# A change to a kernel

A Trainium2 kernel in Tile for eight cores. Each change is traced through the code before it is run; then its result is given, and at the end why.

## The inputs

From the reference program:

~~~python
D_MODEL = 1024
BATCH = 1
SEQ = 1024
DEPTH = 2
GRID_W = 64
CTX_LEN = 256
MIX_WIDTH = D_MODEL
N_MIXERS = 4
GROUP_WIDTH = MIX_WIDTH // N_MIXERS
HEAD_DIM = 64
RWKV_HEADS = GROUP_WIDTH // HEAD_DIM
DECAY_LORA = 64
ICLR_LORA = 64
GATE_LORA = 128
READ_COLS = GATE_LORA + GROUP_WIDTH
STATE_COLS = 2 * GROUP_WIDTH + 2 * DECAY_LORA + 2 * ICLR_LORA
RWKV_COLS = READ_COLS + STATE_COLS
POOL_WINDOWS = (2, 4, 8, 16)
POOL_GROUP_DIM = GROUP_WIDTH // len(POOL_WINDOWS)
FOURIER_GROUPS = 4
FOURIER_GROUP_DIM = GROUP_WIDTH // FOURIER_GROUPS
CONV_WIDTH = 31
N_IN = RWKV_COLS + GROUP_WIDTH + GROUP_WIDTH + 2 * GROUP_WIDTH
D_FF = -(-8 * D_MODEL // (3 * 256)) * 256
RMS_EPS = 1e-6
GN_EPS = 64e-5
LN_EPS = 1e-5
POS_BASE = 10000.0
kernel_name = 'hybrid_rwkv7_pool_fnet_conformer_dit'
~~~

The reference program's inputs, by name, type and shape, before any split over the cores:

~~~text
x: bfloat16 [1, 1024, 1024]
c: bfloat16 [1, 1024]
ctx: bfloat16 [1, 256, 1024]
c_ctx: bfloat16 [1024]
w_mod: bfloat16 [2, 1024, 6144]
b_mod: bfloat16 [2, 6144]
norm1_g: bfloat16 [2, 1024]
norm2_g: bfloat16 [2, 1024]
w_in: bfloat16 [2, 1024, 2176]
w_out: bfloat16 [2, 1024, 1024]
rwkv_mu_prev: bfloat16 [2, 1152]
rwkv_mu_next: bfloat16 [2, 1152]
rwkv_w0: bfloat16 [2, 2, 256]
rwkv_w2: bfloat16 [2, 2, 64, 256]
rwkv_a0: bfloat16 [2, 2, 256]
rwkv_a2: bfloat16 [2, 2, 64, 256]
rwkv_g2: bfloat16 [2, 128, 256]
rwkv_k_k: bfloat16 [2, 256]
rwkv_k_a: bfloat16 [2, 256]
rwkv_r_k: bfloat16 [2, 4, 64]
rwkv_gn_w: bfloat16 [2, 256]
rwkv_gn_b: bfloat16 [2, 256]
pool_w: bfloat16 [2, 4, 64, 64]
pool_scale: bfloat16 [2, 256]
fourier_w: bfloat16 [2, 256, 256]
conv_dw_w: bfloat16 [2, 31, 256]
conv_dw_b: bfloat16 [2, 256]
conv_ln_g: bfloat16 [2, 256]
conv_ln_b: bfloat16 [2, 256]
conv_pw: bfloat16 [2, 256, 256]
ffn_w_in: bfloat16 [2, 1024, 5632]
ffn_w_out: bfloat16 [2, 2816, 1024]
final_norm_g: bfloat16 [1024]
~~~

## The kernel

This version passes the check below. Parts that the changes do not touch are left out, as marked.

~~~python
import math
import numpy as np
import ml_dtypes
import concourse.bass as bass
import concourse.tile as tile
from concourse import mybir
BF = mybir.dt.bfloat16
F32 = mybir.dt.float32
I32 = mybir.dt.int32
A = mybir.AluOpType
AF = mybir.ActivationFunctionType
AX = mybir.AxisListType.X
PSUM = bass.MemoryType.PSUM
GROUP = [list(range(8))]
ALL = ("core_a", "core_b", "hbm")
HEAD = ("core_a", "core_b")
NPBF = ml_dtypes.bfloat16
CDEC = math.exp(-0.5) * 0.5
def input_shard_spec():
    return {
        "x": (None, ALL, None),
        "ctx": (None, ALL, None),
# ... lines 23 to 31 left out
class Pack:
    def __init__(self, lead):
        self.lead, self.cols, self.n = lead, {}, 0
        self.parts = []
    def add(self, name, arr):
        arr = np.asarray(arr, dtype=np.float64)
        self.cols[name] = (self.n, arr.shape[-1])
        self.n += arr.shape[-1]
        self.parts.append(arr)
    def array(self, dt):
        return np.ascontiguousarray(np.concatenate(self.parts, axis=-1).astype(dt))
def make_consts():
# ... lines 44 to 52 left out
    cen = np.eye(64) - 1 / 64
# ... lines 54 to 69 left out
    before = np.stack([i[:, None] < i[None], i[:, None] > i[None]])
    eq = np.stack([eye, eye]).astype(bool)
    after = before.transpose(0, 2, 1)
# ... lines 73 to 83 left out
    dp.add("p", after & blk(16))
    cp = Pack((8,))
    t = np.arange(1024)
    full = 2 * np.pi * (np.outer(t, t) % 1024) / 1024
    tc_ = np.arange(256)
    fullc = 2 * np.pi * (np.outer(tc_, tc_) % 256) / 256
    sl = lambda f, n: np.stack([f[:, n * s:n * s + n].reshape(8, n, n).transpose(1, 0, 2).reshape(n, 8 * n) for s in range(8)])
    pad = lambda z: np.concatenate([z, np.zeros((8, 96, z.shape[2]))], 1)
    cp.add("ctx", sl(np.cos(full) / 32, 128))
    cp.add("stx", sl(-np.sin(full) / 32, 128))
    cp.add("ctc", pad(sl(np.cos(fullc) / 16, 32)))
    cp.add("stc", pad(sl(-np.sin(fullc) / 16, 32)))
    fp = Pack((8,))
    omega = 1.0 / (10000.0 ** (np.arange(256, dtype=np.float32) / np.float32(256)))
    enc = lambda p: np.concatenate([np.sin(p[:, None] * omega), np.cos(p[:, None] * omega)], 1)
    er = enc(np.arange(16).astype(np.float32))
    fp.add("posr", np.stack([er[2 * s:2 * s + 2].T.reshape(4, 128, 2).transpose(1, 0, 2).reshape(128, 8) for s in range(8)]))
    inv = np.zeros((8, 128, 2, 192))
    for s in range(8):
        for j in range(2):
# ... lines 104 to 116 left out
    def __init__(self, nc, t):
        self.nc, self.t, self.seen = nc, t, set()
    def mm(self, out, lhsT, rhs, key=0):
        first = key not in self.seen
        self.seen.add(key)
        if first:
            self.nc.tensor.matmul(out, lhsT, rhs, start=True, stop=True)
        else:
            self.nc.tensor.matmul(out, lhsT, rhs, start=False, stop=True, skip_group_check=True)
class Weights:
    def __init__(self, nc, pool, bufs):
        self.nc, self.pool, self.bufs = nc, pool, bufs
        self.units, self.tiles, self.issued, self.used = [], [], 0, 0
    def add(self, shape, loads):
        self.units.append((shape, loads))
    def issue(self, upto):
        while self.issued < min(upto, len(self.units)):
            shape, loads = self.units[self.issued]
            flat = self.pool.tile([128, 4096], BF, tag="w", bufs=self.bufs, name="w%d" % self.issued)
            n = int(np.prod(shape))
            v = flat[:, 0:n].rearrange("p (k n) -> p k n", k=shape[0])
            for dst, src in loads:
                self.nc.sync.dma_start(out=dst(v), in_=src)
            self.tiles.append(v)
            self.issued += 1
    def fill(self, hold=0, limit=10 ** 9):
        self.issue(min(self.used + self.bufs - hold, limit))
    def next(self):
        self.used += 1
        assert self.used <= self.issued
        return self.tiles[self.used - 1]
DBG = None
class Done(Exception):
    pass
def kernel(tc, ins, outs):
    nc = tc.nc
    with tc.tile_pool(name="sb", bufs=1) as sb, tc.tile_pool(name="ps", bufs=1, space=PSUM) as pp:
        try:
            body(tc, nc, ins, outs, sb, pp)
        except Done:
            pass
def body(tc, nc, ins, outs, sb, pp):
    V, S, T, P = nc.vector, nc.scalar, nc.tensor, nc.gpsimd
    cm, dp, cp, fp, fc = make_consts()
    def dbg(name, ap):
        if DBG != name:
            return
        n = ap.free_size() if hasattr(ap, "free_size") else int(np.prod(ap.shape[1:]))
        p = ap.shape[0]
        tmp = sb.tile([128, 4096], BF, tag="w", bufs=8, name="dbg")[:, 0:n]
        V.memset(tmp[:], 0.0)
        o = tmp[0:p, :]
        if len(ap.shape) == 3:
            o = o.rearrange("p (a b) -> p a b", a=ap.shape[1])
        if len(ap.shape) == 4:
            o = o.rearrange("p (a b c) -> p a b c", a=ap.shape[1], b=ap.shape[2])
        V.tensor_copy(o, ap)
        nc.sync.dma_start(out=outs[0][:, 0:n], in_=tmp[:])
        raise Done()
    def tl(shape, dt=BF, tag=None, bufs=1):
        return sb.tile(shape, dt, tag=tag, name=tag, bufs=bufs)
    def bank(tag="ps", dt=F32):
        t = pp.tile([128, 512 if dt == F32 else 1024], dt, tag=tag, name=tag, bufs=3 if tag == "acc" else 5)
        return Bank(nc, t)
    pid = nc.partition_id()
    dd = pid % 2
    hh = pid // 2
    cmt = tl([128, cm.n], tag="cm")
    cmd = nc.inline_tensor(cm.array(NPBF), name="c_cm")
    nc.sync.dma_start(out=cmt[:, 0:128], in_=cmd[:, 0:128])
    ccr = tl([16, 128], tag="ccr")
    nc.sync.dma_start(out=ccr[0:8, :], in_=ins["c"][0].rearrange("(a b) -> a b", a=8))
    nc.sync.dma_start(out=ccr[8:16, :], in_=ins["c_ctx"].rearrange("(a b) -> a b", a=8))
    ws = Weights(nc, sb, 8)
    full = lambda v: v
    kp = lambda a: a.rearrange("(k p) n -> p k n", p=128)
    def add_mod(l):
        for u in range(2):
            ws.add((8, 384), [(full, kp(ins["w_mod"][l, :, 384 * u:384 * u + 384]))])
    def add_win(l):
        for o, n in ((128, 512), (640, 512), (0, 128), (1152, 512), (1664, 512)):
            ws.add((8, n), [(full, kp(ins["w_in"][l, :, o:o + n]))])
    def add_rest(l):
        for u in range(2):
            ws.add((8, 512), [(full, kp(ins["w_out"][l, :, 512 * u:512 * u + 512]))])
        for u in range(11):
            ws.add((8, 512), [
                ((lambda v: v[:, :, 0:256]), kp(ins["ffn_w_in"][l, :, 256 * u:256 * u + 256])),
                ((lambda v: v[:, :, 256:512]), kp(ins["ffn_w_in"][l, :, 2816 + 256 * u:2816 + 256 * u + 256]))])
        for u in range(6):
            n = min(4, 22 - 4 * u)
            ws.add((n, 1024), [(full, kp(ins["ffn_w_out"][l, 512 * u:512 * u + 128 * n, :]))])
# ... lines 209 to 213 left out
    LIM = len(ws.units)
# ... lines 215 to 236 left out
    for w, name in enumerate(("rwkv_mu_prev", "rwkv_mu_next")):
        for half in range(2):
            nc.sync.dma_start(out=murow[36 * w:36 * w + 36, 64 * half:64 * half + 64], in_=ins[name].rearrange("l (a b) -> (l a) b", a=18))
    nc.sync.dma_start(out=crow[0:62, :, :], in_=ins["conv_dw_w"].rearrange("l t (j c) -> (t j) l c", j=2))
    nc.sync.dma_start(out=cmt[:, 128:], in_=cmd[:, 128:])
    dpt = tl([128, dp.n], tag="dp")
    cpt = tl([128, cp.n], tag="cp")
    def late_loads():
        nc.sync.dma_start(out=dpt[:], in_=nc.inline_tensor(dp.array(NPBF), name="c_dp")[bass.ds(dd, 1)].rearrange("o p n -> (o p) n"))
        nc.sync.dma_start(out=cpt[:], in_=nc.inline_tensor(cp.array(NPBF), name="c_cp")[bass.ds(pid, 1)].rearrange("o p n -> (o p) n"))
    scr = tl([1, 4], tag="scr")
    def fence(ap):
        nc.sync.dma_start(out=scr[0:1, 0:2], in_=ap)
    def pick(pack, t):
        def get(name):
            o, n = pack.cols[name]
            return t[:, o:o + n]
        return get
    CM, DP, CP, FP, FC = pick(cm, cmt), pick(dp, dpt), pick(cp, cpt), pick(fp, fpt), pick(fc, fct)
    ident, ones, identf = CM("ident"), CM("ones"), FC("identf")
    h = tl([128, 8, 160], F32, tag="h")
    xp = bank(dt=BF)
    xpv = xp.t[:].rearrange("p (k t) -> p k t", k=8)
    for k in range(8):
# ... lines 261 to 280 left out
    vec = tl([128, 2, 86], F32, tag="vec")
# ... lines 282 to 291 left out
    modp = []
    def modulation(l):
        mb = bank()
        for u in range(2):
            w = ws.next()
            for j in range(3):
                jj = 3 * u + j
                for k in range(8):
                    mb.mm(mb.t[:, 2 * jj:2 * jj + 2], w[:, k, 128 * j:128 * j + 128], cs[:, k, :])
        ms = tl([128, 12], F32, tag="ms", bufs=2)
        V.tensor_copy(ms[:], mb.t[:, 0:12])
        md = tl([128, 8, 12], F32, tag="md%d" % l)
        with tc.collective(replica_groups=GROUP, shared_outs=[md[:]], sems=1) as cc:
            (r1,) = cc.sems
            inc = cc.remote_dma_broadcast_einops(md[:], ms[:], remote_sem=r1, repeat="R p f -> S p R f")
            cc.wait_inc(r1, inc, acquire=[md[:]])
        mp = tl([128, 48, 2], F32, tag="mp%d" % l)
        V.tensor_tensor(mp[:], md[:].rearrange("p r (j c) -> p (r j) c", c=2),
                        vec[:, l, 0:48].unsqueeze(2).broadcast_to([128, 48, 2]), A.add)
        for k, g in ((1, 48), (4, 56)):
            V.scalar_tensor_tensor(mp[:, 8 * k:8 * k + 8, :], mp[:, 8 * k:8 * k + 8, :], 1.0,
                                   vec[:, l, g:g + 8].unsqueeze(2).broadcast_to([128, 8, 2]), A.add, A.mult)
        V.tensor_scalar(mp[:, 40:48, :], mp[:, 40:48, :], 0.5, None, A.mult)
        modp.append(mp)
        dbg("mp%d" % l, mp[:])
    modulation(0)
    fence(modp[0][0:1, 0, 0:1].bitcast(BF))
    ws.issue(5)
    late_loads()
    ws.issue(7)
    m3 = tl([128, 2, 4, 3], F32, tag="m3")
    V.memset(m3[:], 0.0)
    def musel(dst, lo, idx):
        src = muv[lo:lo + 64, :, bass.ds(idx, 1)] if not isinstance(idx, int) else muv[lo:lo + 64, :, idx:idx + 1]
        for l in range(2):
            V.tensor_copy(m3[lo:lo + 64, l, dst, 0:3:2].unsqueeze(2), src[:, l:4:2, :])
    musel(0, 0, 2 + hh)
    musel(0, 64, 6 + hh)
# ... lines 330 to 340 left out
    def newton(m, n, tag):
        y = tl([128, n], F32, tag=tag + "y", bufs=2)
        t = tl([128, n], F32, tag=tag + "t", bufs=2)
        V.tensor_scalar(t[:].bitcast(I32), m.bitcast(I32), 1, -1, A.logical_shift_right, A.bitwise_xor)
        mg = magic[:, 0:1].broadcast_to([128, n])
        V.tensor_tensor(y[:].bitcast(I32), t[:].bitcast(I32), mg, A.add)
        for _ in range(2):
            V.tensor_tensor(t[:], y[:], y[:], A.mult)
            V.scalar_tensor_tensor(t[:], t[:], -0.5, m, A.mult, A.mult)
            V.scalar_tensor_tensor(y[:], t[:], 1.5, y[:], A.add, A.mult)
        return y
    def rstd(sqs, col, n, eps, tag="rs"):
        b = bank()
        for i, s in enumerate(sqs):
            c = col(i)
            b.mm(b.t[:, c[1]:c[1] + n], s[:, 0:128], c[0])
            b.mm(b.t[:, c[2]:c[2] + n], s[:, 32:160], c[0])
        tot = max(col(i)[2] for i in range(len(sqs))) + n
        m = tl([128, tot], F32, tag=tag + "m", bufs=2)
        V.tensor_scalar(m[:], b.t[:, 0:tot], eps, None, A.add)
        return newton(m[:], tot, tag)
    def norm(mod, l, which, nt, out):
# ... lines 363 to 370 left out
        for a in range(4):
            V.tensor_tensor(hn[:, 2 * a:2 * a + 2, 0:nt], h[:, 2 * a:2 * a + 2, 0:nt],
                            b.t[:, 0:nt].unsqueeze(1).broadcast_to([128, 2, nt]), A.mult)
            for k in (2 * a, 2 * a + 1):
                sh, sc = 8 * which + k, 8 * which + 8 + k
                S.activation(out[:, k, 0:128], hn[:, k, 0:128], AF.Identity, bias=mod[:, sh, 0:1], scale=mod[:, sc, 0:1])
                if nt > 128:
                    P.tensor_scalar(out[:, k, 128:160], hn[:, k, 128:160], mod[:, sc, 1:2], mod[:, sh, 1:2], A.mult, A.add)
    seq = tl([128, 3, 1284], tag="seq")
    for c, n in ((0, 1), (257, 2), (1283, 1)):
        V.memset(seq[:, :, c:c + n], 0.0)
    uh = tl([128, 5, 224], tag="uh")
    V.memset(uh[:], 0.0)
    edo = tl([128, 10, 320], tag="edo")
    V.memset(edo[:, 0:10:9, :], 0.0)
    d0 = tl([128, 3, 192], tag="d0")
    P.memset(d0[:], 0.0)
# ... lines 388 to 393 left out
    bdp = tl([128, 2, 128], tag="bdp")
# ... lines 395 to 404 left out
    pw = tl([128, 2, 256], tag="pw")
    g2 = tl([128, 256], tag="g2")
    bc = tl([128, 3, 64], tag="bc")
    dl = tl([128, 3, 128], tag="dl")
    dgl = tl([128, 3, 128], tag="dgl")
    cw = []
    gfo = tl([128, 2, 512], tag="gfo")
    def prep(l):
        q = nc.sync
        q.dma_start(out=bdl[0:64, 0:64], in_=ins["rwkv_w2"][l, 0])
        q.dma_start(out=bdl[64:128, 64:128], in_=ins["rwkv_a2"][l, 0])
        q.dma_start(out=wa0[0:1, 0:64], in_=ins["rwkv_w0"][l])
        q.dma_start(out=wa0[0:1, 64:128], in_=ins["rwkv_a0"][l])
        for g in range(2):
            o = 64 * g
            q.dma_start(out=bdp[o:o + 64, :, o:o + 64], in_=ins["pool_w"][l, g:4:2].rearrange("g c d -> c g d"))
        q.dma_start(out=wf[:], in_=kp(ins["fourier_w"][l]))
        q.dma_start(out=pw[:], in_=kp(ins["conv_pw"][l]))
        q.dma_start(out=g2[:], in_=ins["rwkv_g2"][l])
        q.dma_start(out=bc[:, 0, :], in_=ins["rwkv_k_a"][l:l + 1, :].broadcast_to([128, 64]))
        q.dma_start(out=bc[:, 1, :], in_=ins["rwkv_r_k"][l].broadcast_to([128, 64]))
        V.tensor_scalar(bc[:, 0, :], bc[:, 0, :], -0.5, None, A.mult)
        V.tensor_scalar(bc[:, 2, :], bc[:, 0, :], 1.0, None, A.add)
        lo, hi = slice(0, 64), slice(64, 128)
        def diag(out, p, n, coef):
            w = n.stop - n.start
            V.tensor_tensor(out, ident[p, n].unsqueeze(1).broadcast_to([p.stop - p.start, 3, w]),
                            coef.unsqueeze(2).broadcast_to([p.stop - p.start, 3, w]), A.mult)
        m3k = tl([128, 3], F32, tag="m3k", bufs=2)
        V.tensor_scalar(m3k[hi, :], m3[hi, l, 0, :], vec[hi, l, 84:85], None, A.mult)
        diag(d0[lo, :, 0:64], lo, lo, m3[lo, l, 0, :])
        diag(d0[hi, :, 64:128], hi, hi, m3k[hi, :])
        diag(d0[hi, :, 128:192], hi, hi, m3[hi, l, 0, :])
        diag(dv[lo], lo, lo, m3[lo, l, 2, :])
        al = slice(0, 128)
        diag(dl[:], al, al, m3[:, l, 1, :])
        diag(dgl[:], al, al, m3[:, l, 3, :])
        cw.clear()
        cf = cvec[:, l, :]
        for c, tag in enumerate(("ta", "tta", "tb", "ttb", "px", "pb", "qb")):
            n = min(10, 62 - 10 * c)
            ct = tl([128, 10, 128], tag=tag)
            P.tensor_tensor(ct[:, 0:n], ident.unsqueeze(1).broadcast_to([128, n, 128]),
                            cf[:, 10 * c:10 * c + n].unsqueeze(2).broadcast_to([128, n, 128]), A.mult)
            cw.extend(ct[:, i, :] for i in range(n))
        for k in range(2):
            b = bank()
            b.mm(b.t[:, 0:256], CM("cd"), wf[:, k, :])
            b.mm(b.t[:, 256:512], CM("sd"), wf[:, k, :])
            S.activation(gfo[:, k, :], b.t[:], AF.Copy)
    prep(0)
    acc_rng = ((0, 3), (3, 6), (6, 8))
    SEG = ((1, 0, 2), (259, 2, 6), (259 + 512, 6, 10))
    tilecol = lambda i: 1 + 128 * i if i < 2 else 259 + 128 * (i - 2)
    for l in range(2):
        last = l == 1
        nt = 128 if last else 160
# ... lines 462 to 465 left out
        sbuf = tl([128, 8, 3, 160], tag="xt")
# ... lines 467 to 495 left out
        with tc.collective(replica_groups=GROUP, shared_outs=[seq[:]], sems=1) as cc:
# ... lines 497 to 499 left out
            i2 = cc.remote_dma_broadcast_einops(seq[:, :, 1:257].rearrange("p b (r t) -> p b r t", r=8), sbuf[:, :, :, 128:160],
                                                remote_sem=r1, rearrange="R p S b t -> S p b R t")
            cc.wait_inc(r1, i1 + i2, acquire=[seq[:]])
        dbg("seq%d" % l, seq[:])
        def uput(j, psum):
            S.activation(uh[:, j, 16:144], psum[:, 0:128], AF.Copy)
            if not last:
                V.tensor_copy(uh[:, j, 176:208], psum[:, 128:160])
# ... lines 508 to 513 left out
        uf = tl([128, 2, 160], tag="uf")
        for m in range(4):
# ... lines 516 to 518 left out
            if m < 2:
                uput(1 + m, b.t)
            else:
                S.activation(uf[:, m - 2, 0:nt], b.t[:, 0:nt], AF.Copy)
        w = ws.next()
        for j in range(2):
            ba, bb = bank(), bank()
            for k in range(8):
                bb.mm(bb.t[:, 0:nt], w[:, k, 256 + 128 * j:256 + 128 * j + 128], hm[:, k, 0:nt])
            for k in range(8):
                ba.mm(ba.t[:, 0:nt], w[:, k, 128 * j:128 * j + 128], hm[:, k, 0:nt])
            th = tl([128, 160], F32, tag="th", bufs=2)
            S.activation(th[:, 0:nt], bb.t[:, 0:nt], AF.Tanh, scale=0.5)
            V.scalar_tensor_tensor(uh[:, 3 + j, 16:144], th[:, 0:128], 1.0, ba.t[:, 0:128], A.add, A.mult)
            if not last:
                V.scalar_tensor_tensor(uh[:, 3 + j, 176:208], th[:, 128:160], 1.0, ba.t[:, 128:160], A.add, A.mult)
        ed = tl([128, 5, 64], tag="ed")
        V.tensor_copy(ed[:, :, 0:32].rearrange("p j (a b) -> p j a b", a=2),
                      uh[:, :, 16:240 - 16].rearrange("p j (a b) -> p j a b", b=16)[:, :, 0:8:7, :])
        V.tensor_copy(ed[:, :, 32:64], uh[:, :, 176:208])
        with tc.collective(replica_groups=GROUP, shared_outs=[edo[:]], sems=1) as cc:
            (r1,) = cc.sems
            i1 = cc.remote_dma_broadcast_einops(edo[:, 1:9, :], ed[:].rearrange("p j t -> p (j t)"), remote_sem=r1, repeat="R p f -> S p R f")
            cc.wait_inc(r1, i1, acquire=[edo[:]])
        lf = edo[:, bass.ds(pid, 1), :].rearrange("p o (j s e t) -> p (o j) s e t", j=5, s=2, e=2)
        rt = edo[:, bass.ds(pid + 2, 1), :].rearrange("p o (j s e t) -> p (o j) s e t", j=5, s=2, e=2)
        for s, (o, n) in enumerate(((0, 128), (160, 32))):
            V.tensor_copy(uh[:, :, o:o + 16], lf[:, :, s, 1, :])
            V.tensor_copy(uh[:, :, o + 16 + n:o + 32 + n], rt[:, :, s, 0, :])
        dbg("uh%d" % l, uh[:])
        pq = tl([128, 512], tag="ke")
        pqc = tl([32, 512], tag="be")
        b = bank()
        for k in range(2):
            b.mm(b.t[:], uf[:, k, 0:128], gfo[:, k, :])
        S.activation(pq[:], b.t[:], AF.Copy)
        if not last:
            b = bank()
            for k in range(2):
                b.mm(b.t[0:32, :], uf[:, k, 128:160], gfo[:, k, :])
            V.tensor_copy(pqc[:], b.t[0:32, :])
        pqa = tl([128, 8, 512], tag="rm")
        pqca = tl([32, 8, 512], tag="xt")
        with tc.collective(replica_groups=GROUP, shared_outs=[pqa[:]] + ([] if last else [pqca[:]]), sems=1) as cc:
            (r1,) = cc.sems
            i1 = cc.remote_dma_broadcast_einops(pqa[:], pq[:], remote_sem=r1, repeat="R p f -> S p R f")
            if not last:
                i1 = i1 + cc.remote_dma_broadcast_einops(pqca[:], pqc[:], remote_sem=r1, repeat="R p f -> S p R f")
            cc.wait_inc(r1, i1, acquire=[pqa[:]] + ([] if last else [pqca[:]]))
        fence(pqa[0:1, 0, 0:2])
        if l == 0:
            ws.fill()
            modulation(1)
        ws.fill()
        ycat = tl([128, 8, 160], tag="ycat")
        nx = 128 if last else 192
        segs = ((0, 0, 128),) if last else ((0, 0, 128), (160, 128, 32))
        b = bank()
        for t in range(3):
            b.mm(b.t[:, 0:nx], dgl[:, t, :], uh[:, 0, 15 + t:15 + t + nx])
        sg = tl([128, 192], tag="sg")
        S.activation(sg[:, 0:nx], b.t[:, 0:nx], AF.Tanh, scale=0.5)
        V.tensor_scalar(sg[:, 0:nx], sg[:, 0:nx], 0.5, 0.5, A.mult, A.add)
        gate = tl([128, 2, 160], tag="gate")
        b = bank()
        for j in range(2):
            for (o, c, n) in segs:
                b.mm(b.t[:, 160 * j + c:160 * j + c + n], g2[:, 128 * j:128 * j + 128], sg[:, o:o + n])
        bview = lambda b: b.t[:, 0:320].rearrange("p (j t) -> p j t", j=2)[:, :, 0:nt]
        S.activation(gate[:, :, 0:nt], bview(b), AF.Copy)
        b = bank()
        taps = [[(0, "d22"), (-1, "d12"), (1, "d12"), (-2, "d01"), (2, "d01")],
                [(t, "d22") for t in range(-3, 4)] + [(-4, "d12"), (4, "d12")] +
                [(t, "d02") for t in (-7, -6, -5, 5, 6, 7)] + [(-8, "d01"), (8, "d01")]]
        for j in range(2):
            for t, name in taps[j]:
                b.mm(b.t[:, 192 * j:192 * j + nx], CM(name), uh[:, 1 + j, 16 + t:16 + t + nx])
        pt = tl([128, 2, 192], F32, tag="cen")
        pd = tl([128, 2, 192], tag="nn")
        V.tensor_tensor(pt[:, :, 0:nx], b.t[:, 0:384].rearrange("p (j t) -> p j t", j=2)[:, :, 0:nx],
                        FP("invc").rearrange("p (j t) -> p j t", j=2)[:, :, 0:nx], A.mult)
        V.tensor_tensor(pd[:, :, 0:nx], pt[:, :, 0:nx], uh[:, 1:3, 16:16 + nx], A.subtract)
        b = bank()
        for j in range(2):
            for (o, c, n) in segs:
                b.mm(b.t[:, 160 * j + c:160 * j + c + n], bdp[:, j, :], pd[:, j, o:o + n])
        for j in range(2):
            V.tensor_scalar(ycat[:, 2 + j, 0:nt], b.t[:, 160 * j:160 * j + nt], vec[:, l, 68 + j:69 + j], None, A.mult)
        b = bank()
        for j in range(2):
            for t in range(31):
                b.mm(b.t[:, 192 * j:192 * j + nx], cw[2 * t + j], uh[:, 3 + j, 1 + t:1 + t + nx])
        hc = tl([128, 2, 160], tag="hc")
        for j in range(2):
            for (o, c, n) in segs:
                S.activation(hc[:, j, c:c + n], b.t[:, 192 * j + o:192 * j + o + n], AF.Identity, bias=vec[:, l, 70 + j:71 + j])
        b = bank()
        for j in range(2):
            for k in range(2):
                b.mm(b.t[:, 160 * j:160 * j + nt], CM("lnc") if j == k else CM("lno"), hc[:, k, 0:nt])
        csq = tl([128, 2, 160], tag="csq", bufs=2)
        if last:
            V.memset(csq[:, :, 128:160], 0.0)
        S.activation(csq[:, :, 0:nt], bview(b), AF.Square)
        y = rstd([csq[:, j, :] for j in range(2)], lambda i: (CM("o256"), 0, 1), 1, 1e-5, tag="rl")
        b2 = bank()
        b2.mm(b2.t[:, 0:128], y[:, 0:1].broadcast_to([128, 128]), identf)
        if not last:
            b2.mm(b2.t[:, 128:160], y[:, 1:2].broadcast_to([128, 128]), identf[:, 96:128])
        cen = tl([128, 2, 160], F32, tag="cen")
        S.activation(cen[:, :, 0:nt], bview(b), AF.Copy)
        V.tensor_tensor(cen[:, :, 0:nt], cen[:, :, 0:nt], b2.t[:, 0:nt].unsqueeze(1).broadcast_to([128, 2, nt]), A.mult)
        for j in range(2):
            V.tensor_scalar(cen[:, j, 0:nt], cen[:, j, 0:nt], vec[:, l, 72 + j:73 + j], vec[:, l, 74 + j:75 + j], A.mult, A.add)
        thc = tl([128, 2, 160], F32, tag="bon2")
        S.activation(thc[:, :, 0:nt], cen[:, :, 0:nt], AF.Tanh, scale=0.5)
        sc = tl([128, 2, 160], tag="sc")
        V.scalar_tensor_tensor(sc[:, :, 0:nt], thc[:, :, 0:nt], 1.0, cen[:, :, 0:nt], A.add, A.mult)
        b = bank()
        for j in range(2):
            for k in range(2):
                b.mm(b.t[:, 160 * j:160 * j + nt], pw[:, k, 128 * j:128 * j + 128], sc[:, k, 0:nt])
        S.activation(ycat[:, 6:8, 0:nt], bview(b), AF.Copy, scale=0.5)
        b = bank()
        for j in range(2):
            for r in range(8):
                for w, name in enumerate(("ctx", "stx")):
                    b.mm(b.t[:, 160 * j:160 * j + 128], pqa[:, r, 256 * w + 128 * j:256 * w + 128 * j + 128], CP(name)[:, 128 * r:128 * r + 128])
        V.tensor_copy(ycat[:, 4:6, 0:128], b.t[:, 0:320].rearrange("p (j t) -> p j t", j=2)[:, :, 0:128])
        if not last:
            b = bank()
            for j in range(2):
                for r in range(8):
                    for w, name in enumerate(("ctc", "stc")):
                        b.mm(b.t[:, 32 * j:32 * j + 32], pqca[:, r, 256 * w + 128 * j:256 * w + 128 * j + 128], CP(name)[0:32, 32 * r:32 * r + 32])
            V.tensor_copy(ycat[:, 4:6, 128:160], b.t[:, 0:64].rearrange("p (j t) -> p j t", j=2))
        dbg("ycat%d" % l, ycat[:, 2:8, 0:nt])
        rkv = tl([128, 10, 4, 64], tag="rkv")
        for i in range(0, 10, 2):
            b = bank()
# ... lines 659 to 667 left out
        for c, i0, i1 in SEG:
# ... lines 669 to 677 left out
        for i0, i1 in ((0, 4), (4, 8), (8, 10)):
# ... lines 679 to 724 left out
        be = tl([128, 10, 64], tag="be")
        V.tensor_tensor(be[:], b0[:], e[:, 3], A.mult)
        ke = tl([128, 10, 64], tag="ke")
        V.tensor_tensor(ke[:], kd[:], e[:, 3], A.mult)
        bon = tl([128, 10, 64], tag="bon")
        pr = tl([128, 10, 64], tag="pr")
# ... lines 731 to 733 left out
        V.tensor_reduce(coef[:], pr[:], AX, A.add)
        V.tensor_tensor(bon[:], vv, coef[:].unsqueeze(2).broadcast_to([128, 10, 64]), A.mult)
        dbg("tm%d" % l, tm[:].rearrange("p a i c -> p (a i) c"))
        ft = tl([128, 5, 4, 128], tag="e")
        for p0 in range(0, 5, 2):
            n = min(2, 5 - p0)
            b = bank(dt=BF)
            for p in range(n):
                for a in range(4):
                    T.transpose(b.t[:, 512 * p + 128 * a:512 * p + 128 * a + 128],
                                tm[:, a, 2 * (p0 + p):2 * (p0 + p) + 2, :].rearrange("p i c -> p (i c)"), ident)
            (S.activation if p0 != 2 else V.tensor_copy)(ft[:, p0:p0 + n].rearrange("p a k t -> p (a k t)"), b.t[:, 0:512 * n],
                                                        *((AF.Copy,) if p0 != 2 else ()))
        rm = tl([128, 10, 3, 128], tag="rm")
        xt = tl([128, 10, 4, 128], tag="xt")
        px = tl([128, 10, 128], tag="px")
# ... lines 750 to 774 left out
        GR = ((0, 4), (4, 8), (8, 10))
        evn = [0]
        def item(tag, mms, out=None):
            o = tl([128, 10, 128], tag=tag) if out is None else out
            for i0, i1 in GR:
# ... lines 780 to 814 left out
        for i0, i1 in ((0, 8), (8, 10)):
# ... lines 816 to 820 left out
        for i0, i1 in GR:
# ... lines 822 to 830 left out
        for i0, i1 in ((0, 8), (8, 10)):
# ... lines 832 to 843 left out
        def slot(i):
            j = 1 - i if i < 2 else 11 - i
            return i + dd * (j - i)
        b1, b2 = bank(), bank()
# ... lines 848 to 856 left out
        for i0, i1 in GR:
# ... lines 858 to 862 left out
                b.mm(o, ident[:, 64 * s:64 * s + 64], ft[:, i // 2, 1, :])
            ii = max(i0, y0)
            S.activation(rpt[0:64, ii:i1], b.t[0:64, 128 * (ii - i0):128 * (i1 - i0)].rearrange("p (i t) -> p i t", t=128), AF.Copy)
        ysb = tl([128, 1280], tag="pa")
        for i0, i1 in GR:
            b = bank("acc")
            ii = max(i0, y0)
            for i in range(ii, i1):
# ... lines 871 to 873 left out
                b.mm(o, zz[:, i, 64:128], rm[:, i, 0, :], key=0)
                b.mm(o, ssf[:, bass.ds(slot(i) * 64, 64)], rpt[:, i, :], key=0)
                b.mm(b.t[64:128, c], bon[:, i, :], ident, key=1)
            V.tensor_copy(ysb[:, 128 * ii:128 * i1], b.t[:, 128 * (ii - i0):128 * (i1 - i0)])
        dbg("ysb%d" % l, ysb[:])
        ret = tl([128, 8, 160], tag="pb")
        with tc.collective(replica_groups=GROUP, shared_outs=[ret[:]], sems=1) as cc:
            (r1,) = cc.sems
            i1 = cc.remote_dma_broadcast_einops(ret[:, :, 0:128], ysb[:, 256:1280].rearrange("p (s t) -> p s t", s=8),
                                                remote_sem=r1, rearrange="R p S t -> S p R t")
            if not last:
                i1 = i1 + cc.remote_dma_broadcast_einops(ret[:, :, 128:160], ysb[:, 0:256].rearrange("p (s t) -> p s t", s=8),
                                                         remote_sem=r1, rearrange="R p S t -> S p R t")
            cc.wait_inc(r1, i1, acquire=[ret[:]])
        wo = [ws.next(), ws.next()]
        accs = [bank("acc") for _ in acc_rng]
        def acc_of(m):
            a = next(a for a, (x, z) in enumerate(acc_rng) if x <= m < z)
            return accs[a], accs[a].t[:, 160 * (m - acc_rng[a][0]):160 * (m - acc_rng[a][0]) + nt]
        def wout(ks):
            for m in range(8):
                a, o = acc_of(m)
                for k in ks:
                    a.mm(o, wo[m // 4][:, k, 128 * (m % 4):128 * (m % 4) + 128], ycat[:, k, 0:nt])
        wout(range(2, 8))
        cb, bb = bank(), bank()
        for j in range(2):
            for hd in range(2):
                for d in range(2):
                    cb.mm(cb.t[:, 160 * j:160 * j + nt], CM("cy%d" % hd), ret[:, 4 * j + 2 * hd + d, 0:nt])
                    bb.mm(bb.t[:, 160 * j:160 * j + nt], CM("cb%d" % hd), ret[:, 4 * j + 2 * hd + d, 0:nt])
        gsq = tl([128, 2, 160], tag="csq", bufs=2)
        if last:
            V.memset(gsq[:, :, 128:160], 0.0)
        S.activation(gsq[:, :, 0:nt], bview(cb), AF.Square)
        bon2 = tl([128, 2, 160], F32, tag="bon2")
        for j in range(2):
            S.activation(bon2[:, j, 0:nt], bb.t[:, 160 * j:160 * j + nt], AF.Identity, bias=vec[:, l, 66 + j:67 + j])
        y = rstd([gsq[:, j, :] for j in range(2)], lambda i: (CM("bo64"), 2 * i, 4 + 2 * i), 2, 64e-5, tag="rg")
        cen = tl([128, 2, 160], F32, tag="cen")
        S.activation(cen[:, :, 0:nt], bview(cb), AF.Copy)
        rb = bank()
# ... lines 916 to 928 left out
        def residual(g):
            for m in range(8):
                a, o = acc_of(m)
                V.scalar_tensor_tensor(h[:, m, 0:128], o[:, 0:128], mod[:, 8 * g + m, 0:1], h[:, m, 0:128], A.mult, A.add)
                if not last:
                    V.scalar_tensor_tensor(h[:, m, 128:160], o[:, 128:160], mod[:, 8 * g + m, 1:2], h[:, m, 128:160], A.mult, A.add)
# ... lines 935 to 939 left out
        for u in range(11):
# ... lines 941 to 945 left out
            for s in range(2):
                for k in range(8):
                    bu.mm(bu.t[:, 160 * s:160 * s + nt], w[:, k, 256 + 128 * s:256 + 128 * s + 128], hm[:, k, 0:nt])
            tg = tl([128, 2, 160], tag="tg", bufs=2)
            S.activation(tg[:, :, 0:nt], bview(bg), AF.Tanh, scale=0.5)
            sgu = tl([128, 2, 160], tag="sgu", bufs=2)
            V.scalar_tensor_tensor(sgu[:, :, 0:nt], tg[:, :, 0:nt], 1.0, bview(bg), A.add, A.mult)
            V.tensor_tensor(act[:, 2 * u:2 * u + 2, 0:nt], sgu[:, :, 0:nt], bview(bu), A.mult)
            ws.fill(limit=LIM if not last else 10 ** 9)
        if not last:
            prep(l + 1)
        accs = [bank("acc") for _ in acc_rng]
        for u in range(6):
            w = ws.next()
            for k in range(w.shape[1]):
                for m in range(8):
                    a, o = acc_of(m)
                    a.mm(o, w[:, k, 128 * m:128 * m + 128], act[:, 4 * u + k, 0:nt])
            ws.fill(limit=LIM if not last else 10 ** 9)
        residual(5)
        dbg("h_%d" % l, h[:])
# ... lines 967 to 977 left out
    fa = [sb.tile([128, 4096], BF, tag="w", bufs=ws.bufs, name="fa%d" % i)[:].rearrange("p (r f) -> p r f", r=8) for i in range(2)]
    with tc.collective(replica_groups=GROUP, shared_outs=fa, sems=1) as cc:
        (r1,) = cc.sems
        inc = 0
        for i in range(2):
            inc = inc + cc.remote_dma_broadcast_einops(fa[i], fo[:, 512 * i:512 * i + 512], remote_sem=r1, repeat="R p f -> S p R f")
        cc.wait_inc(r1, inc, acquire=fa)
    for i in range(2):
        nc.sync.dma_start(out=outs[0][0, :, 512 * i:512 * i + 512].rearrange("(r p) f -> p r f", p=128), in_=fa[i])
~~~

## The check

Each version is built for the chip and then run in the instruction-level simulator with its race detector on. The run must end, and the outputs must be finite and agree with the reference within bounds. A version can fail by a data race, a semaphore race, a deadlock, NaN or inf, wrong values, a read of memory that it has not written, or a refusal by the build. The simulator fills memory that was never written with NaN and refuses most reads of bytes that still belong to an earlier tile. Tile gives a tile its slot at its first write; tiles of one tag take their slots in the order in which the code first writes them, while other ready work may be reordered; a deadlock over slots is found when the kernel is built. The race detector takes semaphore waits and drains, with what follows from them, as order. Queue order serves between TensorE's matmuls and transposes, except in the row-tile case below; on another engine it does not order a compute instruction's write after an earlier compute instruction's read, whatever the distance. It also counts as data races, when nothing orders them, two engines on one PSUM bank and 32-partition quadrant, reads included; two matmuls from different row tiles of one tiling mode into one bank and quadrant; and two Pool instructions in which different Q7 cores both read or both write the same 16 partitions, the cores being counted from each operand's start partition. A wait on an engine's compute instruction covers its earlier compute instructions. Most reads of SBUF or PSUM bytes last written under another tensor's name are refused, padding included.

## Change 1, to the kernel above

~~~diff
--- before.py
+++ after.py
@@ -88,11 +88,11 @@
     tc_ = np.arange(256)
     fullc = 2 * np.pi * (np.outer(tc_, tc_) % 256) / 256
     sl = lambda f, n: np.stack([f[:, n * s:n * s + n].reshape(8, n, n).transpose(1, 0, 2).reshape(n, 8 * n) for s in range(8)])
-    pad = lambda z: np.concatenate([z, np.zeros((8, 96, z.shape[2]))], 1)
     cp.add("ctx", sl(np.cos(full) / 32, 128))
     cp.add("stx", sl(-np.sin(full) / 32, 128))
-    cp.add("ctc", pad(sl(np.cos(fullc) / 16, 32)))
-    cp.add("stc", pad(sl(-np.sin(fullc) / 16, 32)))
+    slc = lambda f: np.stack([f[:, 32 * s:32 * s + 32].reshape(2, 128, 32).transpose(1, 0, 2).reshape(128, 64) for s in range(8)])
+    cp.add("ctc", slc(np.cos(fullc) / 16))
+    cp.add("stc", slc(-np.sin(fullc) / 16))
     fp = Pack((8,))
     omega = 1.0 / (10000.0 ** (np.arange(256, dtype=np.float32) / np.float32(256)))
     enc = lambda p: np.concatenate([np.sin(p[:, None] * omega), np.cos(p[:, None] * omega)], 1)
@@ -175,8 +175,10 @@
         raise Done()
     def tl(shape, dt=BF, tag=None, bufs=1):
         return sb.tile(shape, dt, tag=tag, name=tag, bufs=bufs)
-    def bank(tag="ps", dt=F32):
-        t = pp.tile([128, 512 if dt == F32 else 1024], dt, tag=tag, name=tag, bufs=3 if tag == "acc" else 5)
+    cur = ["ps"]
+    def bank(tag=None, dt=F32):
+        tag = tag or cur[0]
+        t = pp.tile([128, 512 if dt == F32 else 1024], dt, tag=tag, name=tag, bufs={"acc": 2, "mx": 2, "ps": 4}[tag])
         return Bank(nc, t)
     pid = nc.partition_id()
     dd = pid % 2
@@ -246,7 +248,7 @@
         nc.sync.dma_start(out=cpt[:], in_=nc.inline_tensor(cp.array(NPBF), name="c_cp")[bass.ds(pid, 1)].rearrange("o p n -> (o p) n"))
     scr = tl([1, 4], tag="scr")
     def fence(ap):
-        nc.sync.dma_start(out=scr[0:1, 0:2], in_=ap)
+        return tc.issue_after(nc.sync.dma_start(out=scr[0:1, 0:2], in_=ap).ins)
     def pick(pack, t):
         def get(name):
             o, n = pack.cols[name]
@@ -315,10 +317,10 @@
         modp.append(mp)
         dbg("mp%d" % l, mp[:])
     modulation(0)
-    fence(modp[0][0:1, 0, 0:1].bitcast(BF))
-    ws.issue(5)
-    late_loads()
-    ws.issue(7)
+    with fence(modp[0][0:1, 0, 0:1].bitcast(BF)):
+        ws.issue(5)
+        late_loads()
+        ws.issue(7)
     m3 = tl([128, 2, 4, 3], F32, tag="m3")
     V.memset(m3[:], 0.0)
     def musel(dst, lo, idx):
@@ -381,7 +383,7 @@
         V.memset(seq[:, :, c:c + n], 0.0)
     uh = tl([128, 5, 224], tag="uh")
     V.memset(uh[:], 0.0)
-    edo = tl([128, 10, 320], tag="edo")
+    edo = tl([128, 10, 384], tag="edo")
     V.memset(edo[:, 0:10:9, :], 0.0)
     d0 = tl([128, 3, 192], tag="d0")
     P.memset(d0[:], 0.0)
@@ -441,9 +443,9 @@
         diag(dgl[:], al, al, m3[:, l, 3, :])
         cw.clear()
         cf = cvec[:, l, :]
-        for c, tag in enumerate(("ta", "tta", "tb", "ttb", "px", "pb", "qb")):
+        for c, tag in enumerate(("ta", "tta", "tb", "ttb", "px", "pb", "cw6")):
             n = min(10, 62 - 10 * c)
-            ct = tl([128, 10, 128], tag=tag)
+            ct = tl([128, 10 if c < 6 else 2, 128], tag=tag)
             P.tensor_tensor(ct[:, 0:n], ident.unsqueeze(1).broadcast_to([128, n, 128]),
                             cf[:, 10 * c:10 * c + n].unsqueeze(2).broadcast_to([128, n, 128]), A.mult)
             cw.extend(ct[:, i, :] for i in range(n))
@@ -527,132 +529,44 @@
                 bb.mm(bb.t[:, 0:nt], w[:, k, 256 + 128 * j:256 + 128 * j + 128], hm[:, k, 0:nt])
             for k in range(8):
                 ba.mm(ba.t[:, 0:nt], w[:, k, 128 * j:128 * j + 128], hm[:, k, 0:nt])
-            th = tl([128, 160], F32, tag="th", bufs=2)
+            th = tl([128, 160], F32, tag="th")
             S.activation(th[:, 0:nt], bb.t[:, 0:nt], AF.Tanh, scale=0.5)
             V.scalar_tensor_tensor(uh[:, 3 + j, 16:144], th[:, 0:128], 1.0, ba.t[:, 0:128], A.add, A.mult)
             if not last:
                 V.scalar_tensor_tensor(uh[:, 3 + j, 176:208], th[:, 128:160], 1.0, ba.t[:, 128:160], A.add, A.mult)
-        ed = tl([128, 5, 64], tag="ed")
-        V.tensor_copy(ed[:, :, 0:32].rearrange("p j (a b) -> p j a b", a=2),
+        cur[0] = "mx"
+        pq = tl([128, 512], tag="ke")
+        b = bank()
+        for k in range(2):
+            b.mm(b.t[:], uf[:, k, 0:128], gfo[:, k, :])
+        S.activation(pq[:], b.t[:], AF.Copy)
+        cur[0] = "ps"
+        ed = tl([128, 6, 64], tag="ed")
+        V.tensor_copy(ed[:, 0:5, 0:32].rearrange("p j (a b) -> p j a b", a=2),
                       uh[:, :, 16:240 - 16].rearrange("p j (a b) -> p j a b", b=16)[:, :, 0:8:7, :])
-        V.tensor_copy(ed[:, :, 32:64], uh[:, :, 176:208])
+        V.tensor_copy(ed[:, 0:5, 32:64], uh[:, :, 176:208])
+        if not last:
+            V.tensor_copy(ed[:, 5, :].rearrange("p (k t) -> p k t", k=2), uf[:, :, 128:160])
         with tc.collective(replica_groups=GROUP, shared_outs=[edo[:]], sems=1) as cc:
             (r1,) = cc.sems
             i1 = cc.remote_dma_broadcast_einops(edo[:, 1:9, :], ed[:].rearrange("p j t -> p (j t)"), remote_sem=r1, repeat="R p f -> S p R f")
             cc.wait_inc(r1, i1, acquire=[edo[:]])
-        lf = edo[:, bass.ds(pid, 1), :].rearrange("p o (j s e t) -> p (o j) s e t", j=5, s=2, e=2)
-        rt = edo[:, bass.ds(pid + 2, 1), :].rearrange("p o (j s e t) -> p (o j) s e t", j=5, s=2, e=2)
+        lf = edo[:, bass.ds(pid, 1), 0:320].rearrange("p o (j s e t) -> p (o j) s e t", j=5, s=2, e=2)
+        rt = edo[:, bass.ds(pid + 2, 1), 0:320].rearrange("p o (j s e t) -> p (o j) s e t", j=5, s=2, e=2)
         for s, (o, n) in enumerate(((0, 128), (160, 32))):
             V.tensor_copy(uh[:, :, o:o + 16], lf[:, :, s, 1, :])
             V.tensor_copy(uh[:, :, o + 16 + n:o + 32 + n], rt[:, :, s, 0, :])
         dbg("uh%d" % l, uh[:])
-        pq = tl([128, 512], tag="ke")
-        pqc = tl([32, 512], tag="be")
-        b = bank()
-        for k in range(2):
-            b.mm(b.t[:], uf[:, k, 0:128], gfo[:, k, :])
-        S.activation(pq[:], b.t[:], AF.Copy)
-        if not last:
-            b = bank()
-            for k in range(2):
-                b.mm(b.t[0:32, :], uf[:, k, 128:160], gfo[:, k, :])
-            V.tensor_copy(pqc[:], b.t[0:32, :])
         pqa = tl([128, 8, 512], tag="rm")
-        pqca = tl([32, 8, 512], tag="xt")
-        with tc.collective(replica_groups=GROUP, shared_outs=[pqa[:]] + ([] if last else [pqca[:]]), sems=1) as cc:
+        with tc.collective(replica_groups=GROUP, shared_outs=[pqa[:]], sems=1) as cc:
             (r1,) = cc.sems
             i1 = cc.remote_dma_broadcast_einops(pqa[:], pq[:], remote_sem=r1, repeat="R p f -> S p R f")
-            if not last:
-                i1 = i1 + cc.remote_dma_broadcast_einops(pqca[:], pqc[:], remote_sem=r1, repeat="R p f -> S p R f")
-            cc.wait_inc(r1, i1, acquire=[pqa[:]] + ([] if last else [pqca[:]]))
-        fence(pqa[0:1, 0, 0:2])
-        if l == 0:
+            cc.wait_inc(r1, i1, acquire=[pqa[:]])
+        with fence(pqa[0:1, 0, 0:2]):
             ws.fill()
-            modulation(1)
-        ws.fill()
         ycat = tl([128, 8, 160], tag="ycat")
         nx = 128 if last else 192
         segs = ((0, 0, 128),) if last else ((0, 0, 128), (160, 128, 32))
-        b = bank()
-        for t in range(3):
-            b.mm(b.t[:, 0:nx], dgl[:, t, :], uh[:, 0, 15 + t:15 + t + nx])
-        sg = tl([128, 192], tag="sg")
-        S.activation(sg[:, 0:nx], b.t[:, 0:nx], AF.Tanh, scale=0.5)
-        V.tensor_scalar(sg[:, 0:nx], sg[:, 0:nx], 0.5, 0.5, A.mult, A.add)
-        gate = tl([128, 2, 160], tag="gate")
-        b = bank()
-        for j in range(2):
-            for (o, c, n) in segs:
-                b.mm(b.t[:, 160 * j + c:160 * j + c + n], g2[:, 128 * j:128 * j + 128], sg[:, o:o + n])
-        bview = lambda b: b.t[:, 0:320].rearrange("p (j t) -> p j t", j=2)[:, :, 0:nt]
-        S.activation(gate[:, :, 0:nt], bview(b), AF.Copy)
-        b = bank()
-        taps = [[(0, "d22"), (-1, "d12"), (1, "d12"), (-2, "d01"), (2, "d01")],
-                [(t, "d22") for t in range(-3, 4)] + [(-4, "d12"), (4, "d12")] +
-                [(t, "d02") for t in (-7, -6, -5, 5, 6, 7)] + [(-8, "d01"), (8, "d01")]]
-        for j in range(2):
-            for t, name in taps[j]:
-                b.mm(b.t[:, 192 * j:192 * j + nx], CM(name), uh[:, 1 + j, 16 + t:16 + t + nx])
-        pt = tl([128, 2, 192], F32, tag="cen")
-        pd = tl([128, 2, 192], tag="nn")
-        V.tensor_tensor(pt[:, :, 0:nx], b.t[:, 0:384].rearrange("p (j t) -> p j t", j=2)[:, :, 0:nx],
-                        FP("invc").rearrange("p (j t) -> p j t", j=2)[:, :, 0:nx], A.mult)
-        V.tensor_tensor(pd[:, :, 0:nx], pt[:, :, 0:nx], uh[:, 1:3, 16:16 + nx], A.subtract)
-        b = bank()
-        for j in range(2):
-            for (o, c, n) in segs:
-                b.mm(b.t[:, 160 * j + c:160 * j + c + n], bdp[:, j, :], pd[:, j, o:o + n])
-        for j in range(2):
-            V.tensor_scalar(ycat[:, 2 + j, 0:nt], b.t[:, 160 * j:160 * j + nt], vec[:, l, 68 + j:69 + j], None, A.mult)
-        b = bank()
-        for j in range(2):
-            for t in range(31):
-                b.mm(b.t[:, 192 * j:192 * j + nx], cw[2 * t + j], uh[:, 3 + j, 1 + t:1 + t + nx])
-        hc = tl([128, 2, 160], tag="hc")
-        for j in range(2):
-            for (o, c, n) in segs:
-                S.activation(hc[:, j, c:c + n], b.t[:, 192 * j + o:192 * j + o + n], AF.Identity, bias=vec[:, l, 70 + j:71 + j])
-        b = bank()
-        for j in range(2):
-            for k in range(2):
-                b.mm(b.t[:, 160 * j:160 * j + nt], CM("lnc") if j == k else CM("lno"), hc[:, k, 0:nt])
-        csq = tl([128, 2, 160], tag="csq", bufs=2)
-        if last:
-            V.memset(csq[:, :, 128:160], 0.0)
-        S.activation(csq[:, :, 0:nt], bview(b), AF.Square)
-        y = rstd([csq[:, j, :] for j in range(2)], lambda i: (CM("o256"), 0, 1), 1, 1e-5, tag="rl")
-        b2 = bank()
-        b2.mm(b2.t[:, 0:128], y[:, 0:1].broadcast_to([128, 128]), identf)
-        if not last:
-            b2.mm(b2.t[:, 128:160], y[:, 1:2].broadcast_to([128, 128]), identf[:, 96:128])
-        cen = tl([128, 2, 160], F32, tag="cen")
-        S.activation(cen[:, :, 0:nt], bview(b), AF.Copy)
-        V.tensor_tensor(cen[:, :, 0:nt], cen[:, :, 0:nt], b2.t[:, 0:nt].unsqueeze(1).broadcast_to([128, 2, nt]), A.mult)
-        for j in range(2):
-            V.tensor_scalar(cen[:, j, 0:nt], cen[:, j, 0:nt], vec[:, l, 72 + j:73 + j], vec[:, l, 74 + j:75 + j], A.mult, A.add)
-        thc = tl([128, 2, 160], F32, tag="bon2")
-        S.activation(thc[:, :, 0:nt], cen[:, :, 0:nt], AF.Tanh, scale=0.5)
-        sc = tl([128, 2, 160], tag="sc")
-        V.scalar_tensor_tensor(sc[:, :, 0:nt], thc[:, :, 0:nt], 1.0, cen[:, :, 0:nt], A.add, A.mult)
-        b = bank()
-        for j in range(2):
-            for k in range(2):
-                b.mm(b.t[:, 160 * j:160 * j + nt], pw[:, k, 128 * j:128 * j + 128], sc[:, k, 0:nt])
-        S.activation(ycat[:, 6:8, 0:nt], bview(b), AF.Copy, scale=0.5)
-        b = bank()
-        for j in range(2):
-            for r in range(8):
-                for w, name in enumerate(("ctx", "stx")):
-                    b.mm(b.t[:, 160 * j:160 * j + 128], pqa[:, r, 256 * w + 128 * j:256 * w + 128 * j + 128], CP(name)[:, 128 * r:128 * r + 128])
-        V.tensor_copy(ycat[:, 4:6, 0:128], b.t[:, 0:320].rearrange("p (j t) -> p j t", j=2)[:, :, 0:128])
-        if not last:
-            b = bank()
-            for j in range(2):
-                for r in range(8):
-                    for w, name in enumerate(("ctc", "stc")):
-                        b.mm(b.t[:, 32 * j:32 * j + 32], pqca[:, r, 256 * w + 128 * j:256 * w + 128 * j + 128], CP(name)[0:32, 32 * r:32 * r + 32])
-            V.tensor_copy(ycat[:, 4:6, 128:160], b.t[:, 0:64].rearrange("p (j t) -> p j t", j=2))
-        dbg("ycat%d" % l, ycat[:, 2:8, 0:nt])
         rkv = tl([128, 10, 4, 64], tag="rkv")
         for i in range(0, 10, 2):
             b = bank()
@@ -734,6 +648,102 @@
         V.tensor_reduce(coef[:], pr[:], AX, A.add)
         V.tensor_tensor(bon[:], vv, coef[:].unsqueeze(2).broadcast_to([128, 10, 64]), A.mult)
         dbg("tm%d" % l, tm[:].rearrange("p a i c -> p (a i) c"))
+        if l == 0:
+            modulation(1)
+            ws.fill()
+        cur[0] = "mx"
+        b = bank()
+        for t in range(3):
+            b.mm(b.t[:, 0:nx], dgl[:, t, :], uh[:, 0, 15 + t:15 + t + nx])
+        sg = tl([128, 192], tag="sg")
+        S.activation(sg[:, 0:nx], b.t[:, 0:nx], AF.Tanh, scale=0.5)
+        V.tensor_scalar(sg[:, 0:nx], sg[:, 0:nx], 0.5, 0.5, A.mult, A.add)
+        gate = tl([128, 2, 160], tag="gate")
+        b = bank()
+        for j in range(2):
+            for (o, c, n) in segs:
+                b.mm(b.t[:, 160 * j + c:160 * j + c + n], g2[:, 128 * j:128 * j + 128], sg[:, o:o + n])
+        bview = lambda b: b.t[:, 0:320].rearrange("p (j t) -> p j t", j=2)[:, :, 0:nt]
+        S.activation(gate[:, :, 0:nt], bview(b), AF.Copy)
+        b = bank()
+        taps = [[(0, "d22"), (-1, "d12"), (1, "d12"), (-2, "d01"), (2, "d01")],
+                [(t, "d22") for t in range(-3, 4)] + [(-4, "d12"), (4, "d12")] +
+                [(t, "d02") for t in (-7, -6, -5, 5, 6, 7)] + [(-8, "d01"), (8, "d01")]]
+        for j in range(2):
+            for t, name in taps[j]:
+                b.mm(b.t[:, 192 * j:192 * j + nx], CM(name), uh[:, 1 + j, 16 + t:16 + t + nx])
+        pt = tl([128, 2, 192], F32, tag="cen")
+        pd = tl([128, 2, 192], tag="pd")
+        V.tensor_tensor(pt[:, :, 0:nx], b.t[:, 0:384].rearrange("p (j t) -> p j t", j=2)[:, :, 0:nx],
+                        FP("invc").rearrange("p (j t) -> p j t", j=2)[:, :, 0:nx], A.mult)
+        V.tensor_tensor(pd[:, :, 0:nx], pt[:, :, 0:nx], uh[:, 1:3, 16:16 + nx], A.subtract)
+        b = bank()
+        for j in range(2):
+            for (o, c, n) in segs:
+                b.mm(b.t[:, 160 * j + c:160 * j + c + n], bdp[:, j, :], pd[:, j, o:o + n])
+        for j in range(2):
+            V.tensor_scalar(ycat[:, 2 + j, 0:nt], b.t[:, 160 * j:160 * j + nt], vec[:, l, 68 + j:69 + j], None, A.mult)
+        b = bank()
+        for j in range(2):
+            for t in range(31):
+                b.mm(b.t[:, 192 * j:192 * j + nx], cw[2 * t + j], uh[:, 3 + j, 1 + t:1 + t + nx])
+        hc = tl([128, 2, 160], tag="hc")
+        for j in range(2):
+            for (o, c, n) in segs:
+                S.activation(hc[:, j, c:c + n], b.t[:, 192 * j + o:192 * j + o + n], AF.Identity, bias=vec[:, l, 70 + j:71 + j])
+        b = bank()
+        for j in range(2):
+            for k in range(2):
+                b.mm(b.t[:, 160 * j:160 * j + nt], CM("lnc") if j == k else CM("lno"), hc[:, k, 0:nt])
+        csq = tl([128, 2, 160], tag="csq")
+        if last:
+            V.memset(csq[:, :, 128:160], 0.0)
+        S.activation(csq[:, :, 0:nt], bview(b), AF.Square)
+        cen = tl([128, 2, 160], F32, tag="cen")
+        S.activation(cen[:, :, 0:nt], bview(b), AF.Copy)
+        y = rstd([csq[:, j, :] for j in range(2)], lambda i: (CM("o256"), 0, 1), 1, 1e-5, tag="rl")
+        b2 = bank()
+        b2.mm(b2.t[:, 0:128], y[:, 0:1].broadcast_to([128, 128]), identf)
+        if not last:
+            b2.mm(b2.t[:, 128:160], y[:, 1:2].broadcast_to([128, 128]), identf[:, 96:128])
+        V.tensor_tensor(cen[:, :, 0:nt], cen[:, :, 0:nt], b2.t[:, 0:nt].unsqueeze(1).broadcast_to([128, 2, nt]), A.mult)
+        for j in range(2):
+            V.tensor_scalar(cen[:, j, 0:nt], cen[:, j, 0:nt], vec[:, l, 72 + j:73 + j], vec[:, l, 74 + j:75 + j], A.mult, A.add)
+        thc = tl([128, 2, 160], F32, tag="bon2")
+        S.activation(thc[:, :, 0:nt], cen[:, :, 0:nt], AF.Tanh, scale=0.5)
+        sc = tl([128, 2, 160], tag="sc")
+        V.scalar_tensor_tensor(sc[:, :, 0:nt], thc[:, :, 0:nt], 1.0, cen[:, :, 0:nt], A.add, A.mult)
+        b = bank()
+        for j in range(2):
+            for k in range(2):
+                b.mm(b.t[:, 160 * j:160 * j + nt], pw[:, k, 128 * j:128 * j + 128], sc[:, k, 0:nt])
+        S.activation(ycat[:, 6:8, 0:nt], bview(b), AF.Copy, scale=0.5)
+        b = bank()
+        for j in range(2):
+            for r in range(8):
+                for w, name in enumerate(("ctx", "stx")):
+                    b.mm(b.t[:, 160 * j:160 * j + 128], pqa[:, r, 256 * w + 128 * j:256 * w + 128 * j + 128], CP(name)[:, 128 * r:128 * r + 128])
+        V.tensor_copy(ycat[:, 4:6, 0:128], b.t[:, 0:320].rearrange("p (j t) -> p j t", j=2)[:, :, 0:128])
+        if not last:
+            pqc = tl([128, 2, 512], tag="xt")
+            uc = edo[:, 1:9, 320:384].rearrange("p r (k t) -> p k r t", k=2)
+            ucc = tl([128, 2, 256], tag="ucc")
+            V.tensor_copy(ucc[:].rearrange("p k (r t) -> p k r t", r=8), uc)
+            for m in range(2):
+                b = bank()
+                for k in range(2):
+                    b.mm(b.t[:], ucc[:, k, 128 * m:128 * m + 128], gfo[:, k, :])
+                S.activation(pqc[:, m, :], b.t[:], AF.Copy)
+            b = bank()
+            for j in range(2):
+                for m in range(2):
+                    for w, name in enumerate(("ctc", "stc")):
+                        b.mm(b.t[:, 32 * j:32 * j + 32], pqc[:, m, 256 * w + 128 * j:256 * w + 128 * j + 128], CP(name)[:, 32 * m:32 * m + 32])
+            V.tensor_copy(ycat[:, 4:6, 128:160], b.t[:, 0:64].rearrange("p (j t) -> p j t", j=2))
+        dbg("ycat%d" % l, ycat[:, 2:8, 0:nt])
+        cur[0] = "ps"
+        hp = tc.high_priority(2000)
+        hp.__enter__()
         ft = tl([128, 5, 4, 128], tag="e")
         for p0 in range(0, 5, 2):
             n = min(2, 5 - p0)
@@ -863,6 +873,7 @@
                 b.mm(o, ident[:, 64 * s:64 * s + 64], ft[:, i // 2, 1, :])
             ii = max(i0, y0)
             S.activation(rpt[0:64, ii:i1], b.t[0:64, 128 * (ii - i0):128 * (i1 - i0)].rearrange("p (i t) -> p i t", t=128), AF.Copy)
+        hp.__exit__(None, None, None)
         ysb = tl([128, 1280], tag="pa")
         for i0, i1 in GR:
             b = bank("acc")
@@ -886,7 +897,7 @@
                                                          remote_sem=r1, rearrange="R p S t -> S p R t")
             cc.wait_inc(r1, i1, acquire=[ret[:]])
         wo = [ws.next(), ws.next()]
-        accs = [bank("acc") for _ in acc_rng]
+        accs = [bank("acc"), bank("acc"), bank("mx")]
         def acc_of(m):
             a = next(a for a, (x, z) in enumerate(acc_rng) if x <= m < z)
             return accs[a], accs[a].t[:, 160 * (m - acc_rng[a][0]):160 * (m - acc_rng[a][0]) + nt]
@@ -902,7 +913,7 @@
                 for d in range(2):
                     cb.mm(cb.t[:, 160 * j:160 * j + nt], CM("cy%d" % hd), ret[:, 4 * j + 2 * hd + d, 0:nt])
                     bb.mm(bb.t[:, 160 * j:160 * j + nt], CM("cb%d" % hd), ret[:, 4 * j + 2 * hd + d, 0:nt])
-        gsq = tl([128, 2, 160], tag="csq", bufs=2)
+        gsq = tl([128, 2, 160], tag="csq")
         if last:
             V.memset(gsq[:, :, 128:160], 0.0)
         S.activation(gsq[:, :, 0:nt], bview(cb), AF.Square)
@@ -954,7 +965,7 @@
             ws.fill(limit=LIM if not last else 10 ** 9)
         if not last:
             prep(l + 1)
-        accs = [bank("acc") for _ in acc_rng]
+        accs = [bank("acc"), bank("acc"), bank("mx")]
         for u in range(6):
             w = ws.next()
             for k in range(w.shape[1]):
~~~

### Trace

**Step 1. The diff, in order.**
1. `cp`: `pad` goes; `slc` makes `ctc`, `stc` [8, 128, 64] instead of 256 columns.
2. `bank`: default tag from `cur[0]`; bufs acc 2, mx 2, ps 4.
3. `fence` returns an `issue_after` context; weight and constant loads go inside it.
4. `edo` grows from 320 to 384 columns.
5. The seventh convolution tile moves from tag `qb` to `cw6`, shape [128, 2, 128].
6. `th` bufs 1.
7. `pq` is computed earlier, in an mx bank, tag `ke`.
8. `ed` becomes [128, 6, 64]; row 5 carries the context part of `uf`.
9. `lf`, `rt` read columns 0:320.
10. The old `pqc`, `pqca` and their broadcast go; the fill sits in the fence.
11. `modulation(1)` and the gate, pool, convolution and Fourier blocks move to just before `ft`, all but `modulation(1)` on mx banks; `pd` gets its own tag, `csq` bufs 1, `cen` is copied before `rstd`; the context product goes through `ucc` and `pqc` (tag `xt`).
12. `tc.high_priority(2000)` spans `ft` to `rpt`.
13. `accs` takes acc, acc, mx, twice; `gsq` bufs 1.

**Step 2. Context DFT constants.** `f[:, 32s:32s+32]` is [256, 32], reshaped [2, 128, 32], transposed and flattened to [128, 64]. Column `32*m + t` at partition p is row `128m + p`. The reader takes `CP(name)[:, 32*m:32*m+32]` against `pqc[:, m, ...]`, whose partition p is context token 128m+p. With m = 0 that is tokens 0..127, with m = 1 tokens 128..255. Both sides agree, and both matmul operands span 128 partitions.

**Step 3. Bytes of the new path in layer 0.** `ed[:, 5, :]` viewed `(k t)` is [128, 2, 32], matching `uf[:, :, 128:160]`. Flattened, row 5 lies at 320..383, and the broadcast puts rank r in `edo[:, 1+r, 320:384]`. `uc` gives [p, k, r, t], and `ucc[:, k, 32r+t]` is context token 32r+t. For r = 0, 3, 7 these are tokens from 0, 96 and 224. The product with `gfo[:, k, :]`, [128, 512], fills one 2 KiB bank. The result has the meaning of the old `pqca`.

**Step 4. PSUM banks.** 2 + 2 + 4 = 8 banks, the whole of PSUM. Can the mx pair stall? In the norm part, b (the `lnc` product) takes mx slot 0, `rstd` takes slot 1, and b2 needs slot 0 again. Readers of b are the `csq` square and `S.activation(cen[:, :, 0:nt], bview(b), AF.Copy)`, now both written before `rstd`. Slot 0 is released without needing b2, so that line closes it. In the old order the copy followed b2, which would have been a cycle with two slots. At `wout`, the third accumulator takes one mx slot; `cb`, `bb` and `rb` use ps, since `cur[0] = "ps"` was restored. The `ysb` loop takes acc three times, each released by its copy, before the accumulators are taken.

**Step 5. SBUF tags over the moved block.** `cw` sits in `ta, tta, tb, ttb, px, pb, cw6`. The visible later users (`px`, `pb` for `ret`) come after the convolution in the code. Lines 679 to 724 and `item` are left out in part, so other users of those tags cannot be checked. `pqa` in `rm` is read before `rm` is written; `pqc` in `xt` is read before `xt`; `pq` in `ke` has its broadcast before `ke`. `pd` no longer uses `nn`. These orders are consistent in the printed lines.

**Step 6. Weights.** After `modulation(0)` two units are used, after the input projections seven. The fill issues up to 15. `modulation(1)` then takes units 8 and 9, so `self.used <= self.issued` holds, and the following fill issues up to 17. `modp[1]` is needed only in layer 1. `issue_after` adds edges on the sync queue behind the fence; nothing before the fence depends on the loads inside it in the printed lines.

**Step 7. Is every byte of `ed` written before the broadcast, in both layers?** The source is `ed[:].rearrange("p j t -> p (j t)")`: all 384 columns, 768 bytes per partition, regardless of `last`. The writers are:
- `ed[:, 0:5, 0:32]`: half of each of rows 0 to 4;
- `ed[:, 0:5, 32:64]`: the other half;
- `if not last: V.tensor_copy(ed[:, 5, :]...`: row 5.

For l = 0, `last` is False and all six rows are written. For l = 1, `last` is True, and row 5, columns 320..383, has no writer.

**Step 8. Does something else cover row 5 in layer 1?** `ed = tl([128, 6, 64], tag="ed")` is inside the layer loop, so l = 1 makes a new tile in the one `ed` slot. The bytes at 320..383 were last written by layer 0's tile. No memset touches `ed`; those on `edo` cover only its halo rows 0 and 9 and are not the source. The old code had five rows, each fully written in both layers. The values would be unused in layer 1, since `uc` is behind `if not last`, but the DMA still reads them. The check refuses most reads of bytes still belonging to an earlier tile. Both tiles carry the name argument "ed", but they are different tiles; a fresh tile does not inherit the former contents.

**Step 9. Is a similar partial tile handled elsewhere?** `csq` gets `V.memset(csq[:, :, 128:160], 0.0)` when `last`, precisely where `rstd` reads all 160 columns. `ed` has no counterpart.

**Step 10. Remaining places.** `th` with one slot makes the second trip's write follow the first trip's readers, which costs time only. `lf` and `rt` on 0:320 split as 5·2·2·16 = 320. Space: `edo` +1280, `ed` +128, `pd` +768, `ucc` +1024 and `cw6` +512 bytes against `th`, `csq` and `cp` savings; growth is small and the total cannot be formed. `ucc`, `pqc` and `cpt` are SBUF operands and each matmul output is within one bank. The priority block keeps the tags' write order.

**Step 11. Forecast.** The printed lines show no slot cycle or illegal operand in the build. Layer 1's edge broadcast reads 64 columns of `ed` that its tile never wrote, on every schedule. That should be met first, as a read of stale tile bytes.

Verdict before the run: it reads memory that it has not written, or goes out of bounds (chance of passing: 8 in 100).

### Result

The version read memory that it had not written, or went out of bounds.

~~~text
concourse.bass_interp.WorkerFailure: Worker process crashed during simulation: 6 (exit code 1)
Worker 6 raised RuntimeError: Attempt to read data for sbuf tensor ed_3167 (id: 236) accessed memory that's potentially conflicting with
- ed_678 (line 177, id: 75)
~~~

## Trying a fix

Steps 7 and 8 found this fault: `ed_3167` is the second layer's tile, `ed_678` the first's, in the one slot of tag `ed`, made at line 177 in `tl`. Row 5 needs a writer when `last` is true. A memset there keeps the broadcast's shape unchanged.

~~~diff
--- before.py
+++ after.py
@@ -548,4 +548,6 @@
         if not last:
             V.tensor_copy(ed[:, 5, :].rearrange("p (k t) -> p k t", k=2), uf[:, :, 128:160])
+        else:
+            V.memset(ed[:, 5, :], 0.0)
         with tc.collective(replica_groups=GROUP, shared_outs=[edo[:]], sems=1) as cc:
             (r1,) = cc.sems
~~~

With the memset all 384 columns of `ed` are written in both layers, and the broadcast waits for it as for the other writers. The zeros land in columns 320 to 383 of `edo`, which layer 1 never reads. No tile, bank or semaphore count is added. What remains is a fault later in layer 1 or in the race report that the crash hid; the printed lines show none. Chance of passing: 85 in 100.

The patched version passed the check.

The run confirms that the one memset is enough in the simulator; the patched version was not run on a chip. It removes the refused read, since the source row now has a writer in both layers, and the added wait on the Vector write is a true dependence. It changes no value that the kernel uses, since layer 1 never reads the columns that the zeros reach, so the memset only serves the check. It gives up one small write and keeps sending 64 unused columns per rank in layer 1. The printed code shows no other place to mend.

## Why change 1 failed

The rule comes from the check: most reads of bytes last written by an earlier tile are refused, this broadcast's source included, even under the same tag and even where the value is discarded. Before the change `ed` had five rows, and the two copies filled all of them in both layers.

By the code, only the checker objects to the values. The stale columns would land in `edo[:, 1:9, 320:384]`, whose only reader `uc` is under `if not last`.

The trace in hindsight. The forecast was right. Steps 7 and 8 decided it, and their counts hold: 6·64 = 384 columns is 768 bytes per partition, of which the last 64 columns are bare.

Step 4 is false in "In the old order the copy followed b2, which would have been a cycle with two slots". The `cen` copy reads only b and needs nothing from b2; as ready work it may be placed ahead of b2's first matmul, so there is no dependency cycle. "b2 needs slot 0 again" does not hold either: b2's matmul reads `y`, which is computed only after `rstd` has read its own bank into `m`, so that bank's slot can be free for b2 by then.

Step 5 and Step 6's unit numbers rest partly on left-out lines. The patched version passes with only the memset added, which settles the doubts about banks, tags, weights and space for the simulator.

To carry over. When a tile gains a row that only some loop trips write, check that every whole-tile read, broadcast sources included, is narrowed on the other trips or finds the row filled, even where the receiver ignores the extra columns.
